# A change to a kernel

A Trainium2 kernel in raw Bass. Each change is traced through the code before it is run; then its result is given, and at the end why.

## The inputs

From the reference program:

~~~python
D_MODEL = 1024
BATCH = 1
SEQ = 256
DEPTH = 2
PLE_DIM = 256
EPS = 1e-6
CHUNK = 64
ROPE_THETA = 10000.0
RET_HEADS = 4
RET_DK = 128
RET_DV = 256
RET_QK = RET_HEADS * RET_DK
RET_V = RET_HEADS * RET_DV
GDN_HEADS = 8
GDN_DK = 128
GDN_DV = 128
GDN_QK = GDN_HEADS * GDN_DK
GDN_V = GDN_HEADS * GDN_DV
GDN_CONV_DIM = 2 * GDN_QK + GDN_V
CONV_WIDTH = 4
D_FF = 2816
N_EXPERTS = 8
TOP_K = 2
D_FF_EXPERT = 1408
N_DENSE = (DEPTH + 1) // 2
N_MOE = DEPTH // 2
OFF_RQ = RET_QK
OFF_RK = OFF_RQ + RET_QK
OFF_RV = OFF_RK + RET_V
OFF_RG = OFF_RV + RET_V
OFF_GQKV = OFF_RG + GDN_CONV_DIM
OFF_GZ = OFF_GQKV + GDN_V
OFF_GA = OFF_GZ + GDN_HEADS
OFF_GB = OFF_GA + GDN_HEADS
OFF_MG_RET = OFF_GB + D_MODEL
D_IN = OFF_MG_RET + D_MODEL
SPLIT_IDX = (OFF_RQ, OFF_RK, OFF_RV, OFF_RG, OFF_GQKV, OFF_GZ, OFF_GA, OFF_GB, OFF_MG_RET)
N_MIXERS = 2
N_A_LAYERS = (DEPTH + 1) // 2
N_B_LAYERS = DEPTH // 2
HG_EXPAND = 128
HG_HEADS = D_MODEL // HG_EXPAND
HG_KDIM = HG_EXPAND
HG_CHUNK = 32
def setup_inputs(seed=0):
    out = dict(first_inputs(seed))
    for name, value in second_inputs(seed + 1).items():
        if name != "x":
            out[name + "_2"] = value
    return out
def setup_inputs(seed=0):
    import zlib
    import numpy as np
    out = dict(_drawn_inputs(seed))
    spreads = {}
    factors = {'norm_ple': 8.0}
    for name, (base, spread) in spreads.items():
        noise = np.random.default_rng([zlib.crc32(name.encode()), seed]).standard_normal(out[name].shape)
        drawn = base * np.exp(spread * noise) if base else spread * noise
        out[name] = jnp.asarray(drawn.astype(out[name].dtype))
    for name, factor in factors.items():
        out[name] = (out[name] * factor).astype(out[name].dtype)
    return out
~~~

## The kernel

This version passes the check below. Parts that the changes do not touch are left out, as marked.

~~~python
from contextlib import ExitStack
import numpy as np
import concourse.bass as bass
from concourse import mybir
F32 = mybir.dt.float32
U32 = mybir.dt.uint32
I32 = mybir.dt.int32
ALU = mybir.AluOpType
ACT = mybir.ActivationFunctionType
AX = mybir.AxisListType.X
P = 128
T = 256
# ... lines 13 to 18 left out
GH = 8
HALF = 4
# ... lines 21 to 27 left out
HG_C = 32
# ... lines 29 to 32 left out
def shape_constants():
# ... lines 34 to 55 left out
    c["hg"] = ((i[:, None] <= i[None, :]) & (i[:, None] // HG_C == i[None, :] // HG_C)).astype(f)
# ... lines 57 to 77 left out
def host_layout(x):
# ... lines 79 to 84 left out
    for l in range(DEPTH):
# ... lines 86 to 91 left out
        b[f"alog{l}"] = np.broadcast_to(x["a_log"][l][None, :], (P, GH))
        b[f"dtb{l}"] = np.broadcast_to(x["dt_bias"][l][None, :], (P, GH))
# ... lines 94 to 101 left out
def build(nc, columns, ins, out, unit_freed):
    ctx = ExitStack()
    with ctx:
# ... lines 105 to 137 left out
        hsum, hms, hrs = small_tile(16), small_tile(16), small_tile(16)
# ... lines 139 to 151 left out
        psum_full = sem("psum_full")
        act_step, dve_step, pool_step = sem("act_step"), sem("dve_step"), sem("pool_step")
# ... lines 154 to 157 left out
        nat_ready, t_by_dve, t_by_act = sem("nat_ready"), sem("t_by_dve"), sem("t_by_act")
# ... lines 159 to 167 left out
        hn_sq, hn_ms, hn_rs = sem("hn_sq"), sem("hn_ms"), sem("hn_rs")
# ... lines 169 to 177 left out
        hg_q, hg_f, hg_lb, hg_ff, hg_ln, hg_b, hg_exp, hg_mul, hg_nat, hg_a, hg_s, hg_lo = (
            sem(n) for n in ("hg_q", "hg_f", "hg_lb", "hg_ff", "hg_ln", "hg_b", "hg_exp", "hg_mul", "hg_nat", "hg_a", "hg_s", "hg_lo"))
        at_v, at_s, at_p, at_t, at_o, at_lse, at_lo, at_part = (
            sem(n) for n in ("at_v", "at_s", "at_p", "at_t", "at_o", "at_lse", "at_lo", "at_part"))
        y_zero, gate_row, ple_out, plg_out, hg_v, hg_gt, tab_sin = (
            sem(n) for n in ("y_zero", "gate_row", "ple_out", "plg_out", "hg_v", "hg_gt", "tab_sin"))
# ... lines 184 to 209 left out
        def slab_list():
# ... lines 211 to 249 left out
            for l in range(DEPTH):
                if l % 2 == 0:
# ... lines 252 to 256 left out
                    halves("ho", ins["hgrn_w_out_2"][0])
# ... lines 258 to 350 left out
        def full(eng, name):
            eng.wait_ge(*full_at[name])
            return ps[slot_of[name]]
        def free(name):
            freed_now[name] = (name_of[id(last[0][0])], last[0][1])
# ... lines 356 to 359 left out
        def dstep(dve, i_):
            steps["dve"] += 1
            i_.then_inc(tick(dve_step), 1)
            dve.wait_ge(dve_step, steps["dve"])
# ... lines 364 to 377 left out
        def linear_t(pe, slab, unit, src=uT, first=None, early=False, between=None, ready=None):
            acc = take_unit(pe, unit)
            for half in range(2):
                if ready is not None:
                    ready(half)
# ... lines 383 to 392 left out
        def linear_t_tile(pe, acc, w, half, m, src, first=None):
# ... lines 394 to 697 left out
        def turn_pe(pe, name, src):
            pe.wait_ge(nat_ready, T_ORDER.index(name) + 1)
# ... lines 700 to 713 left out
        def halves_pe(pe, name, src, lo_ready, lo_n, slab, unit, dst, early=False):
# ... lines 715 to 729 left out
            pe.wait_ge(nat_ready, turned(name))
# ... lines 731 to 826 left out
        def rope_pool(pool, n, dst, cos, ready=None):
            pool.wait_ge(*((rope_in, n + 1) if ready is None else ready))
            pool.tensor_tensor(dst.rearrange("p (a t) -> p a t", a=4), rope_x[n % 2].rearrange("p (a t) -> p a t", a=4),
                               cos.unsqueeze(1).broadcast_to([P, 4, T]), ALU.mult).then_inc(tick(rope_cos), 1)
        def rope_dve(dve, n, dst, sin, half, scale=None, ready=None):
            dve.wait_ge(*((rope_in, n + 1) if ready is None else ready))
            if n:
                dve.wait_ge(rope_out, n)
            for a in (0, half):
                b = half - a
                i_ = dve.tensor_tensor(rope_tmp[a:a + half].rearrange("p (a t) -> p a t", a=4),
                                       rope_x[n % 2][b:b + half].rearrange("p (a t) -> p a t", a=4),
                                       sin[b:b + half].unsqueeze(1).broadcast_to([half, 4, T]), ALU.mult)
# ... lines 840 to 842 left out
            if scale is not None:
                dstep(dve, i_)
                d4 = dst.rearrange("p (a t) -> p a t", a=4)
                i_ = dve.tensor_tensor(d4, d4, scale.unsqueeze(1).broadcast_to([P, 4, T]), ALU.mult)
# ... lines 847 to 923 left out
        def mixer_tail_pe(pe, l):
# ... lines 925 to 949 left out
            for t in range(TT):
                acc = take_unit(pe, f"v{l}{t}")
                for n in range(GH):
# ... lines 953 to 957 left out
            pe.matmul(acc[:, 0:GH], triu, g0, start=True, stop=True)
            pe.matmul(acc[:, GH:2 * GH], ones, g0, start=True, stop=False)
            mm = pe.matmul(acc[:, GH:2 * GH], triu, g1, start=False, stop=True)
# ... lines 961 to 967 left out
            for j in range(2):
                linear_t(pe, f"wo{l}", f"wo{l}{j}", merged, early=bool(j),
                         ready=lambda half: pe.wait_ge(merged_out, 4 * l + 3 + half))
# ... lines 971 to 988 left out
        def solve_pe(pe, l, half):
            def spread(n):
                i = l * GH + n
# ... lines 992 to 998 left out
            def gram(n):
                i = l * GH + n
# ... lines 1001 to 1009 left out
            h0 = half * HALF
            spread(h0)
            for n in range(h0, h0 + HALF):
                if n + 1 < h0 + HALF:
                    spread(n + 1)
                gram(n)
                for i in range(2):
                    beside_pe(pe, l, 24 * half + 2 * (n - h0) + i)
# ... lines 1018 to 1046 left out
            for i in range(HALF):
                mm = pe.matmul(acc[:, i * P:(i + 1) * P], XT[:, i, :], vb[:, 0, (h0 + i) * P:(h0 + i + 1) * P],
# ... lines 1049 to 1052 left out
            for i in range(HALF):
# ... lines 1054 to 1057 left out
            for i in range(HALF):
                mm = pe.matmul(acc[:, i * P:(i + 1) * P], XT[:, HALF + i, :], vb[:, 1, (h0 + i) * P:(h0 + i + 1) * P],
# ... lines 1060 to 1063 left out
            for i in range(HALF):
# ... lines 1065 to 1070 left out
        def mixer_act(act, l):
# ... lines 1072 to 1124 left out
            for half in range(2):
                s = 2 * l + half
                for n in range(half * HALF, half * HALF + HALF):
                    i = l * GH + n
# ... lines 1129 to 1146 left out
            turn_lo_act(act, f"ogdn{l}", oT, col(f"gdn_gn{l}").broadcast_to([P, KT]))
# ... lines 1148 to 1184 left out
        def mixer_dve(dve, l):
# ... lines 1186 to 1208 left out
            def retention(what):
# ... lines 1210 to 1237 left out
                if n == RET_H - 1:
                    dve.nop().then_inc(tick(nat_ready), 1)
# ... lines 1240 to 1298 left out
            dve.tensor_tensor(g2(gx), ga, col(f"dtb{l}").unsqueeze(1).broadcast_to([P, TT, GH]), ALU.add).then_inc(tick(ab_x), 1)
# ... lines 1300 to 1308 left out
            i_ = dve.scalar_tensor_tensor(gbeta[:, :, 0:2].rearrange("p c t -> p t c"), g2(gx), -1.0,
                                     nea.unsqueeze(1).broadcast_to([P, TT, GH]), ALU.mult, ALU.mult)
# ... lines 1311 to 1317 left out
            for t in range(TT):
                unit = f"v{l}{t}"
                acc = full(dve, unit)
                i_ = dve.tensor_tensor(vb[:, t, :].rearrange("p (n c) -> p n c", c=P), acc[:, :].rearrange("p (n c) -> p n c", c=P),
                                       gbeta[:, :, 2 + t].unsqueeze(2).broadcast_to([P, GH, P]), ALU.mult)
# ... lines 1323 to 1331 left out
            turn_hi_dve(dve, f"ogdn{l}", oT, col(f"gdn_gn{l}").broadcast_to([P, KT]))
# ... lines 1333 to 1376 left out
        def solve_dve(dve, l, half):
            s = 2 * l + half
            h0 = half * HALF
            def decay(n):
# ... lines 1381 to 1384 left out
                dve.tensor_scalar(d[:, T:384], acc[:, P:T], gcn[:, GH + n:GH + n + 1], 0.0, ALU.subtract, ALU.min).then_inc(tick(dec_arg), 1)
                dve.tensor_tensor(kb[n % 2], cv[:, 8 + n, :], acc[:, 512:768], ALU.mult).then_inc(tick(kb_out), 1)
                free(unit)
            decay(h0)
            for n in range(h0, h0 + HALF):
                if n + 1 < h0 + HALF:
# ... lines 1391 to 1393 left out
                dve.wait_ge(dec_mask, 2 * (l * GH + n) + 2)
                dve.tensor_tensor(AT[:, n - h0, :], acc[:, 0:384], decS[n % 2], ALU.mult).then_inc(tick(a_out), 1)
                dve.tensor_tensor(QK[:, n - h0, :], acc[:, 512:896], decI[n % 2], ALU.mult).then_inc(tick(a_out), 1)
# ... lines 1397 to 1400 left out
            idb = ident.unsqueeze(1).broadcast_to([P, 8, P])
# ... lines 1402 to 1431 left out
            dve.nop().then_inc(tick(nat_ready if half else gdn_lo), 1)
        def head_norm_dve(dve, n, unit, gated, hsqr):
# ... lines 1434 to 1438 left out
            i_ = dve.tensor_tensor(hsqr.rearrange("p (n c) -> p n c", c=P), acc[:, :].rearrange("p (n c) -> p n c", c=P),
                                   hrs[:, 0:8].unsqueeze(2).broadcast_to([P, 8, P]), ALU.mult)
            dstep(dve, i_)
            free(unit)
            src = hsqr.rearrange("p (t n c) -> p t n c", n=4, c=P) if len(gated.shape) == 4 else hsqr.rearrange("p (n c) -> p n c", c=P)
            dstep(dve, dve.tensor_tensor(gated, gated, src, ALU.mult))
        def head_norm_pool(pool, n):
            pool.wait_ge(hn_ms, n + 1)
            pool.tensor_tensor(hrs[:, 0:8], hms[:, 0:8], mhalf[:, 0:8], ALU.pow).then_inc(tick(hn_rs), 1)
        def heads_pool(pool, n, k0, k1):
            pool.wait_ge(hn_ms, n + 1)
            pool.tensor_tensor(hrs[:, k0:k1], hms[:, k0:k1], mhalf[:, k0:k1], ALU.pow).then_inc(tick(hn_rs), 1)
        def mixer_pool(pool, l):
# ... lines 1452 to 1459 left out
            def spread(n):
                if l * GH + n >= 2:
                    pool.wait_ge(kb_out, l * GH + n - 1)
                pool.tensor_copy(bc[n % 2], gbeta[:, n, :].unsqueeze(2).broadcast_to([P, 4, P])).then_inc(tick(ab_bc), 1)
            spread(0)
            for half in range(2):
                s = 2 * l + half
                h0 = half * HALF
                for n in range(h0, h0 + HALF):
                    i = l * GH + n
                    if n + 1 < h0 + HALF:
# ... lines 1471 to 1476 left out
                pool.wait_ge(a_out, 2 * (l * GH + h0 + HALF))
                for lev in range(7):
# ... lines 1479 to 1482 left out
                    m = col(f"mg{lev}").unsqueeze(1).broadcast_to([P, HALF, P])
                    pool.tensor_tensor(CT[:, 0:HALF, :], AT[:, :, 0:P], m, ALU.mult)
                    pool.tensor_tensor(CT[:, HALF:8, :], AT[:, :, T:384], m, ALU.mult).then_inc(tick(c_out), 1)
                if half == 0:
                    spread(HALF)
# ... lines 1488 to 1619 left out
        def quad_up_dve(dve, name, e, g, before_last=None, after_last=None):
# ... lines 1621 to 1643 left out
            hg = hid_of(name, e, g).rearrange("p a t -> p (a t)")
            if name == "ffn1":
                dstep(dve, dve.tensor_tensor(sil[:, 0:n * T], sil[:, 0:n * T], both_t[:, 0:n * T], ALU.mult))
                i_ = dve.tensor_tensor(hid[g][:, 0:n, :], sil[:, 0:n * T].rearrange("p (a t) -> p a t", t=T),
                                       gateb[:, e:e + 1, :].broadcast_to([P, n, T]), ALU.mult)
            else:
                i_ = dve.tensor_tensor(hg, sil[:, 0:n * T], both_t[:, 0:n * T], ALU.mult)
# ... lines 1651 to 2223 left out
        def moe_dve(dve):
# ... lines 2225 to 2234 left out
            other, own = l2.unsqueeze(2).broadcast_to(full4), l2.unsqueeze(3).broadcast_to(full4)
            dve.tensor_tensor(four(gt4), other, own, ALU.is_gt)
            dstep(dve, dve.tensor_tensor(four(eq4), other, own, ALU.is_equal))
            low = col("low").rearrange("p (r e) -> p r e", e=EXPERTS).unsqueeze(1).broadcast_to(full4)
# ... lines 2239 to 2255 left out
            dstep(dve, dve.tensor_tensor(cmp8, key.unsqueeze(1).broadcast_to(full3), key.unsqueeze(2).broadcast_to(full3), ALU.is_gt))
            dstep(dve, dve.tensor_reduce(rank8, cmp8, AX, ALU.add))
            dstep(dve, dve.tensor_tensor(oh8, rank8.unsqueeze(1).broadcast_to(full3),
                                         col("order", 0, 8).unsqueeze(2).broadcast_to(full3), ALU.is_equal))
            dstep(dve, dve.tensor_tensor(ix8, oh8, col("order", 0, 8).unsqueeze(1).broadcast_to(full3), ALU.mult))
            dstep(dve, dve.tensor_reduce(ixs, ix8, AX, ALU.add))
            dve.tensor_copy(by_rank, ixs).then_inc(tick(rt_idx), 1)
            oh4 = oh8.unsqueeze(1).broadcast_to(full4)
            per_e = lambda x: x.rearrange("p (t e) -> p t e", t=TT).unsqueeze(2).broadcast_to(full4)
# ... lines 2265 to 2330 left out
        def moe_pool(pool):
            stat_pool(pool, "ffn1")
            pool.wait_ge(rt_l, 1)
            pool.tensor_copy(gbc, pg[:, :, 0:N_WIDE].unsqueeze(3).broadcast_to([P, TT, N_WIDE, P])).then_inc(tick(gate_b), 1)
# ... lines 2335 to 2393 left out
        def ple_dve(dve, l):
# ... lines 2395 to 2402 left out
            dve.tensor_tensor(plg[:, 0:4, :], acc[:, :].rearrange("p (k t) -> p k t", t=T),
                              rbs.unsqueeze(1).broadcast_to([P, 4, T]), ALU.mult).then_inc(tick(plg_raw), 1)
# ... lines 2405 to 2519 left out
        def post_dve(dve, name, following):
# ... lines 2521 to 2523 left out
            yg = yg_ffn if name in BLOCKED else yg_mix
            root_dve(dve, name)
            base = 4 * ["spost0", "spostf0", "spost1", "spostf1"].index(name)
            for i, (a, b) in enumerate(PARTS):
                c = slice(a * T, b * T)
                dve.wait_ge(y_out, base + i + 1)
                i_ = dve.tensor_tensor(yg[:, a:b, :], yg[:, a:b, :], rbs.unsqueeze(1).broadcast_to([P, b - a, T]), ALU.mult)
                dstep(dve, i_)
                dve.tensor_tensor(flat8(h)[:, c], flat8(h)[:, c], flat8(yg)[:, c], ALU.add).then_inc(tick(h_new), 1)
            if following is not None:
                n, sqb = SQ_ORDER.index(following), flat8(squares(following))
                dve.wait_ge(sq_done, 4 * n + 1)
                dstep(dve, dve.tensor_tensor(half_sum, sqb[:, 0:2 * T], sqb[:, 2 * T:4 * T], ALU.add))
                dve.tensor_tensor(sq_acc, half_sum[:, 0:T], half_sum[:, T:2 * T], ALU.add).then_inc(tick(sq_sum), 1)
        NC = T // HG_C
        hq = area(0, 2048).rearrange("p (k t) -> p k t", t=T)
        hk = area(2, 2048).rearrange("p (k t) -> p k t", t=T)
        hf = area(4, 2048).rearrange("p (k t) -> p k t", t=T)
        hv = area(6, 2048).rearrange("p (t d) -> p t d", t=TT)
        hg = area(8, 2048).rearrange("p (t d) -> p t d", t=TT)
        ki = area(10, 2048).rearrange("p (k t) -> p k t", t=T)
        ke = area(12, 2048).rearrange("p (k t) -> p k t", t=T)
        hb = area(14, 2048).rearrange("p (k t) -> p k t", t=T)
        kn = area(16, 2048).rearrange("p (t d) -> p t d", t=TT)
        aT = area(18, 2048).rearrange("p (t n c) -> p t n c", t=TT, c=P)
        S = [area(k, 1024).rearrange("p (n c) -> p n c", c=P) for k in (20, 2, 3, 4, 5, 14, 15, 21)]
        s_tmp = area(22, 1024).rearrange("p (n c) -> p n c", c=P)
        hsq2 = [area(23, 1024), area(10, 1024)]
        hcol = {4: 0, 5: 8, 6: 12}
        lasts = small_tile(GH * NC).rearrange("p (n c) -> p n c", c=NC)
        def final_pe(pe):
            pe.wait_ge(gsq_done, 1)
            stat_pe(pe, "final")
            spread_pe(pe, "smix0")
        def hgrn_pe(pe):
            quad_pe(pe, "hq", False, sums_ready=TQ_AT["smix0"], first="smix0", s1=area(22, 2048))
            quad_pe(pe, "hf", False)
            quad_pe(pe, "hv", True)
            quad_pe(pe, "hgt", True)
            pe.wait_ge(hg_mul, 6)
            for t in range(TT):
                acc = take_unit(pe, f"kn{t}")
                for n in range(GH):
                    mm = pe.transpose(acc[:, n * P:(n + 1) * P], ke[:, n, t * P:(t + 1) * P], ident)
                mm.then_inc(tick(psum_full), 1)
            for t in range(TT):
                acc = take_unit(pe, f"ha{t}")
                for n in range(GH):
                    c = slice(t * P, (t + 1) * P)
                    mm = pe.matmul(acc[:, n * P:(n + 1) * P], ki[:, n, c], hq[:, n, c], start=True, stop=True)
                mm.then_inc(tick(psum_full), 1)
            pe.wait_ge(hg_nat, 2)
            pe.wait_ge(hg_v, 1)
            def grow_state(c):
                t, r = c // 4, HG_C * (c % 4)
                acc_u = take_unit(pe, f"hu{c}", 2 + c % 2)
                for n in range(GH):
                    mm = pe.matmul(acc_u[:, n * P:(n + 1) * P], kn[r:r + HG_C, t, n * P:(n + 1) * P],
                                   hv[r:r + HG_C, t, n * P:(n + 1) * P], start=True, stop=True, tile_position=(r, 0))
                mm.then_inc(tick(psum_full), 1)
            def within(t):
                pe.wait_ge(hg_a, t + 1)
                acc = take_unit(pe, f"ho{t}", t)
                for n in range(GH):
                    pe.matmul(acc[:, n * P:(n + 1) * P], aT[:, t, n, :], hv[:, t, n * P:(n + 1) * P],
                              start=(n % 4 == 0), stop=True, skip_group_check=True)
            def across(c0, c1):
                t = c0 // 4
                acc = ps[slot_of[f"ho{t}"]]
                pe.wait_ge(hg_s, c1 - 1)
                for n in range(GH):
                    for c in range(c0, c1):
                        r = HG_C * (c % 4)
                        mm = pe.matmul(acc[r:r + HG_C, n * P:(n + 1) * P], hq[:, n, c * HG_C:(c + 1) * HG_C],
                                       S[c][:, n, :], start=False, stop=True, skip_group_check=True, tile_position=(0, r))
                current[0] = f"ho{t}"
                mm.then_inc(tick(psum_full), 1)
            within(0)
            grow_state(0)
            grow_state(1)
# ... lines 2604 to 2611 stand in the diff
            halves_pe(pe, "so0", hg, hg_lo, 1, "ho", "wo", oT, early=True)
            stat_pe(pe, "spost0")
        def hgrn_act(act):
            shift_act(act, "smix0", mod[:, 0:8])
            flat = lambda x, j: x[:, 4 * j:4 * j + 4, :].rearrange("p a t -> p (a t)")
            quad_snaps(act, "hq", snap_buffers(20))
            quad_done(act, "hq")
            for j in range(2):
                act.activation(flat(hq, j), flat(hq, j), ACT.Silu).then_inc(tick(hg_q), 1)
            quad_snaps(act, "hf", snap_buffers(20))
            quad_done(act, "hf")
            for j in range(2):
                act.activation(flat(hk, j), flat(hf, j), ACT.Sigmoid, scale=-1.0).then_inc(tick(hg_f), 1)
                act.activation(flat(hf, j), flat(hf, j), ACT.Sigmoid).then_inc(tick(hg_f), 1)
            quad_snaps(act, "hv", snap_buffers(20), ("P4", "P1"))
            for j in range(2):
                act.wait_ge(hg_ff, j + 1)
                act.activation(flat(hf, j), flat(hf, j), ACT.Ln).then_inc(tick(hg_ln), 1)
            quad_snaps(act, "hv", snap_buffers(20), ("P5", "P6"))
            for j in range(2):
                act.wait_ge(hg_b, 2 * j + 1)
                act.activation(flat(hf, j), flat(hb, j), ACT.Exp).then_inc(tick(hg_exp), 1)
                act.activation(flat(ki, j), flat(hb, j), ACT.Exp, scale=-1.0).then_inc(tick(hg_exp), 1)
                act.wait_ge(hg_b, 2 * j + 2)
                act.activation(flat(ke, j), flat(ke, j), ACT.Exp).then_inc(tick(hg_exp), 1)
            quad_snaps(act, "hgt", snap_buffers(20))
            quad_done(act, "hgt")
            act.activation(hg, hg, ACT.Silu).then_inc(tick(hg_gt), 1)
            for t in range(TT):
                act.activation(kn[:, t, :], full(act, f"kn{t}")[:, :], ACT.Copy).then_inc(tick(hg_nat), 1)
                free(f"kn{t}")
            for t in range(TT):
                act_sq = full(act, f"ho{t}")
                for part in ((0, 1024),) if t == 0 else ((0, 512), (512, 1024)):
                    act.activation(hsq2[t][:, part[0]:part[1]], act_sq[:, part[0]:part[1]], ACT.Square).then_inc(tick(hn_sq), 1)
            turn_lo_act(act, "so0", oT, col("hgng"))
            post_act(act, "spost0", ["wo0", "wo1"], grow)
        def hgrn_dve(dve):
            token_quad_dve(dve, "smix0")
            final_h_dve(dve)
            for part in (0, 1):
                quad_sums_dve(dve, "hq", part)
            dve.wait_ge(hg_lb, 2)
            dstep(dve, dve.reciprocal(lbr, lbe))
            dstep(dve, dve.tensor_tensor(lbr, lbe, lbr, ALU.mult))
            dstep(dve, dve.tensor_tensor(lbs, lbr, lbr, ALU.subtract))
            dstep(dve, dve.tensor_scalar(oml, lbs, -1.0, 1.0, ALU.mult, ALU.add))
            flat = lambda x, j: x[:, 4 * j:4 * j + 4, :].rearrange("p a t -> p (a t)")
            for part in (2, 3):
                quad_sums_dve(dve, "hq", part)
            dve.memset(aT.rearrange("p t n c -> p (t n c)"), 0.0)
            for which in ("11", "12", "21", "22"):
                quad_add_dve(dve, "hq", which, snap_buffers(20), hq)
            for part in range(4):
                quad_sums_dve(dve, "hf", part)
            for which in ("11", "12", "21", "22"):
                quad_add_dve(dve, "hf", which, snap_buffers(20), hf)
            for j in range(2):
                if j:
                    quad_sums_dve(dve, "hv", 0)
                dve.wait_ge(hg_f, 2 * j + 2)
                for n in range(4 * j, 4 * j + 4):
                    dve.tensor_scalar(hf[:, n, :], hf[:, n, :], oml[:, n:n + 1], lbs[:, n:n + 1], ALU.mult, ALU.add)
                    i_ = dve.tensor_scalar(hk[:, n, :], hk[:, n, :], oml[:, n:n + 1], None, ALU.mult)
                i_.then_inc(tick(hg_ff), 1)
            for part in (1, 2, 3):
                quad_sums_dve(dve, "hv", part)
            quad_add_dve(dve, "hv", "11", snap_buffers(20), hv)
            for j in range(2):
                dve.wait_ge(hg_ln, j + 1)
                for n in range(4 * j, 4 * j + 4):
                    i_ = dve.tensor_tensor_scan(hb[:, n, :], col("reset"), hf[:, n, :], 0.0, ALU.mult, ALU.add)
                i_.then_inc(tick(hg_b), 1)
                dve.wait_ge(hg_b, 2 * j + 1)
                bj = hb[:, 4 * j:4 * j + 4, :].rearrange("p n (c s) -> p (n c) s", s=HG_C)
                dve.tensor_tensor(ke[:, 4 * j:4 * j + 4, :].rearrange("p n (c s) -> p (n c) s", s=HG_C),
                                  bj[:, :, HG_C - 1:HG_C].broadcast_to([P, 4 * NC, HG_C]), bj, ALU.subtract).then_inc(tick(hg_b), 1)
            for which in ("12", "21", "22"):
                quad_add_dve(dve, "hv", which, snap_buffers(20), hv)
            dve.wait_ge(q_out, 4 * (quad_no["hv"] + 1))
            dve.nop().then_inc(tick(hg_v), 1)
            for part in range(4):
                quad_sums_dve(dve, "hgt", part)
            for j in range(2):
                dve.wait_ge(hg_exp, 3 * j + 1)
                dve.wait_ge(hg_q, j + 1)
                dve.tensor_copy(lasts[:, 4 * j:4 * j + 4, :], hf[:, 4 * j:4 * j + 4, :].rearrange("p n (c s) -> p n c s", s=HG_C)[:, :, :, HG_C - 1])
                dve.tensor_tensor(flat(hq, j), flat(hq, j), flat(hf, j), ALU.mult).then_inc(tick(hg_mul), 1)
                dve.wait_ge(hg_exp, 3 * j + 2)
                dve.tensor_tensor(flat(ki, j), flat(ki, j), flat(hk, j), ALU.mult).then_inc(tick(hg_mul), 1)
                dve.wait_ge(hg_exp, 3 * j + 3)
                dve.tensor_tensor(flat(ke, j), flat(ke, j), flat(hk, j), ALU.mult).then_inc(tick(hg_mul), 1)
            for which in ("11", "12", "21", "22"):
                quad_add_dve(dve, "hgt", which, snap_buffers(20), hg)
            for t in range(TT):
                unit = f"ha{t}"
                acc = full(dve, unit)
                m = col("hg").bitcast(U32).unsqueeze(1).broadcast_to([P, GH, P])
                dve.copy_predicated(aT[:, t], m, acc[:, :].rearrange("p (n c) -> p n c", c=P)).then_inc(tick(hg_a), 1)
                free(unit)
            def state(c):
                unit = f"hu{c}"
                acc = full(dve, unit)
                v = acc[:, :].rearrange("p (n c) -> p n c", c=P)
                if c == 0:
                    dve.tensor_copy(S[1], v).then_inc(tick(hg_s), 1)
                    free(unit)
                    dve.wait_ge(hg_s, 1)
                    return
                dstep(dve, dve.tensor_tensor(s_tmp, S[c], lasts[:, :, c:c + 1].broadcast_to([P, GH, P]), ALU.mult))
                dve.tensor_tensor(S[c + 1], s_tmp, v, ALU.add).then_inc(tick(hg_s), 1)
                free(unit)
                dve.wait_ge(hg_s, c + 1)
            def head_sums(n, t, h0, h1):
                k = hcol[n]
# ... lines 2727 to 2755 stand in the diff
            post_dve(dve, "spost0", "sffn0")
        PAIRS = GH // 2
        cos2, sin2 = area(24, T), area(24.25, T)
        ang, kf = area(24.5, T), area(24.75, T)
        posi = kf.bitcast(I32)
        aq, ak = ([area(6 * (g % 2) + o, 2048).rearrange("p (k t) -> p k t", t=T) for g in range(3)] for o in (0, 2))
        av = [area(6 * (g % 2) + 4, 2048).rearrange("p (t d) -> p t d", t=TT) for g in range(3)]
        ao = [area(12 + 2 * g, 2048).rearrange("p (t d) -> p t d", t=TT) for g in range(3)]
        xf_ = xn.rearrange("p t d -> p (t d)")
        nmx, zs, rz, wg = (xf_[:, 1536 + 48 * k:1584 + 48 * k] for k in range(4))
        mx3, wsum = (xf_[:, 1792 + 16 * k:1808 + 16 * k] for k in range(2))
        def w_pair(x, j):
            return x.rearrange("p (g n) -> p g n", g=3)[:, :, 4 * j:4 * j + 4]
        ss = [area(18, 768).rearrange("p (n c) -> p n c", n=2), area(21, 768).rearrange("p (n c) -> p n c", n=2)]
        pt = [xf_[:, 768 * k:768 * (k + 1)].rearrange("p (n c) -> p n c", n=2) for k in range(2)]
        PHASES = ("P4", "P1", "P2", "P5", "P6", "P3", "P7")
        def attention_order():
            def phases(g, which):
                order = ("P1", "P2", "P4") + PHASES[3:] if (g, which) == (0, 0) else PHASES
                return [("ph", g, which, p) for p in order]
            steps_ = [("s", 0), ("s", 1), ("t", 0), ("s", 2), ("t", 1), ("o", 0), ("s", 3), ("t", 2), ("o", 1), ("t", 3), ("o", 2), ("o", 3)]
            seq = phases(0, 0) + phases(0, 1) + phases(0, 2)
            beside = {0: {"P1": "s1", "P2": "t0", "P6": "s2 t1", "P3": "o0", "P7": "s3"},
                      1: {"P4": "t2", "P5": "o1", "P6": "t3", "P3": "o2", "P7": "o3"}}
            for g in range(2):
                seq.append(("s", g, 0, None))
                for which in range(2):
                    for step in phases(g + 1, which):
                        seq.append(step)
                        seq += [(w[0], g, int(w[1]), None) for w in beside[which].get(step[3], "").split()]
                for step in phases(g + 1, 2):
                    seq.append(step)
                    if g == 1 and step[3] in ("P5", "P3"):
                        seq.append(("s", 2, ("P5", "P3").index(step[3]), None))
            return seq + [(w, 2, pr, None) for w, pr in steps_[2:]]
        AT_SEQ = attention_order()
        at_sums = [area(16 + 0.5 * i, 512).rearrange("p (k t) -> p k t", t=P) for i in range(4)]
        at_snap = [area(k, 512) for k in (23, 23.5, 24.5, 25)]
        rope_pair = [v.rearrange("p (a t) -> p a t", t=T) for v in rope_x]
        def rope_ready(g, j):
            return q_out, 4 * quad_no[f"at{g}{j // 2}"] + 2 + 2 * (j % 2)
        ROPE0 = 2 * DEPTH
        def chunk_dst(g, j):
            return (aq, aq, ak, ak)[j][g][:, 4 * (j % 2):4 * (j % 2) + 4, :].rearrange("p a t -> p (a t)")
        def attn_pe(pe):
            stat_pe(pe, "smix1")
            quad_slot = 2 if slot_of["stsmix1"] < 2 else 0
            ready, slot = {}, [2 - quad_slot]
            def other_slot():
                slot[0] = 2 * (2 - quad_slot) + 1 - slot[0]
                return slot[0]
            for what, g, j, p in AT_SEQ:
                i = g * PAIRS + j
                if what == "ph":
                    if p == ("P1" if g + j == 0 else "P4"):
                        first = dict(first="smix1", s1=area(14, 2048), sums_ready=TQ_AT["smix1"]) if g + j == 0 else {}
                        ready = dict(quad_phases_pe(pe, f"at{g}{j}", j == 2, sums=at_sums, slots=(quad_slot + 1, quad_slot), **first))
                    ready[p]()
                elif what == "s":
                    pe.wait_ge(rope_out, ROPE0 + 4 * g + 4)
                    acc = take_unit(pe, f"as{g}{j}", other_slot())
                    for n in range(2):
                        q, k = aq[g][:, 2 * j + n, :], ak[g][:, 2 * j + n, :]
                        pe.matmul(acc[:, n * 512:n * 512 + P], q[:, 0:P], k[:, 0:P], start=True, stop=True)
                        mm = pe.matmul(acc[:, n * 512 + P:n * 512 + 384], q[:, P:T], k, start=True, stop=True)
                    mm.then_inc(tick(psum_full), 1)
                elif what == "t":
                    pe.wait_ge(at_p, i + 1)
                    acc = take_unit(pe, f"aw{g}{j}", other_slot())
                    for n in range(2):
                        for b in range(3):
                            mm = pe.transpose(acc[:, n * 512 + b * P:n * 512 + (b + 1) * P], ss[j % 2][:, n, b * P:(b + 1) * P], ident)
                    mm.then_inc(tick(psum_full), 1)
                else:
                    pe.wait_ge(at_t, i + 1)
                    pe.wait_ge(q_out, 4 * (quad_no[f"at{g}2"] + 1))
                    acc = take_unit(pe, f"ao{g}{j}", other_slot())
                    for n in range(2):
                        p_ = pt[j % 2][:, n, :]
                        v = av[g][:, :, (2 * j + n) * P:(2 * j + n + 1) * P]
# ... lines 2836 to 2874 left out
        def attn_dve(dve):
# ... lines 2876 to 2891 left out
            w4 = lambda x: x.rearrange("p (n t) -> p t n", t=TT).unsqueeze(3)
            pair_of = lambda x, j: x[:, :, j * 256:(j + 1) * 256].rearrange("p t (n c) -> p t n c", c=P)
            def pair_exponents(j):
# ... lines 2895 to 2899 left out
                dve.tensor_tensor(w_pair(wg, j), m.unsqueeze(1).broadcast_to([P, 3, 4]), w_pair(nmx, j),
                                  ALU.subtract).then_inc(tick(at_part), 1)
            def pair_weights(j):
# ... lines 2903 to 2915 left out
                dstep(dve, dve.tensor_tensor(w_pair(wg, j), w_pair(wg, j), s_.unsqueeze(1).broadcast_to([P, 3, 4]), ALU.mult))
                for g in range(2):
                    o = pair_of(ao[g], j)
                    i_ = dve.tensor_tensor(o, o, w4(wg[:, g * 16 + 4 * j:g * 16 + 4 * j + 4]).broadcast_to([P, TT, 2, P]), ALU.mult)
                dstep(dve, i_)
                dstep(dve, dve.tensor_tensor(pair_of(ao[0], j), pair_of(ao[0], j), pair_of(ao[1], j), ALU.add))
            def turn_rope(g, j):
                if g + j == 0:
                    dve.wait_ge(rope_tab, 1)
                rope_dve(dve, ROPE0 + 4 * g + j, chunk_dst(g, j), sin2, 32, ready=rope_ready(g, j))
            for what, g, j, p in AT_SEQ:
# ... lines 2927 to 2948 left out
                elif what == "s":
# ... lines 2950 to 2954 left out
                    m = col(f"at{g}").unsqueeze(1).broadcast_to([P, 2, 384])
# ... lines 2956 to 2966 left out
                elif what == "o":
# ... lines 2968 to 2975 left out
                    i_ = dve.tensor_tensor(dst, src, w4((wg if g == 2 else rz)[:, c:c + 4]).broadcast_to([P, TT, 2, P]), ALU.mult)
                    i_.then_inc(tick(at_o), 1)
                    free(unit)
                    if g == 2:
                        dve.wait_ge(at_o, 2 * PAIRS + j + 1)
                        i_ = dve.tensor_tensor(pair_of(ao[0], j), pair_of(ao[0], j), pair_of(ao[2], j), ALU.add)
                        if j % 2:
                            i_.then_inc(tick(nat_ready if j == 3 else at_lo), 1)
# ... lines 2984 to 3143 left out
def layout(inputs):
# ... lines 3145 to 3154 left out
    arrays["crow"] = np.ascontiguousarray(np.broadcast_to(x["c_2"], (P, D)))
# ... lines 3156 to 3159 left out
    arrays["pos"] = np.ascontiguousarray(np.broadcast_to(x["positions_2"], (P, T)))
# ... lines 3161 to 3176 left out
~~~

## The check

Each version is built for the chip and then run in the instruction-level simulator with its race detector on. The run must end, and the outputs must be finite and agree with the reference within bounds. A version can fail by a data race, a semaphore race, a deadlock, NaN or inf, wrong values, a read of memory that it has not written, or a refusal by the build. The simulator fills memory that was never written with NaN and refuses most reads of bytes that still belong to an earlier tile.

## Change 1, to the kernel above

~~~diff
--- before.py
+++ after.py
@@ -2604,8 +2604,9 @@
             within(1)
             for c in range(2, 4):
                 grow_state(c)
+            grow_state(4)
             across(1, 4)
-            for c in range(4, NC - 1):
+            for c in range(5, NC - 1):
                 grow_state(c)
             across(4, NC)
             next_slot[0] = 2
@@ -2727,29 +2728,32 @@
                 dve.wait_ge(hn_sq, n + 1)
                 dstep(dve, dve.tensor_reduce(hsum[:, k:k + h1 - h0], hsq2[t][:, h0 * P:h1 * P].rearrange("p (n c) -> p n c", c=P), AX, ALU.add))
                 dve.tensor_scalar(hms[:, k:k + h1 - h0], hsum[:, k:k + h1 - h0], 1.0 / P, EPS, ALU.mult, ALU.add).then_inc(tick(hn_ms), 1)
-            def head_gate(n, t, h0, h1, ready):
+            def head_gate(t, h0, h1):
+                if t + h0 == 0:
+                    dve.wait_ge(hg_gt, 1)
+                acc = full(dve, f"ho{t}")
+                return dve.tensor_tensor(hg[:, t, h0 * P:h1 * P], hg[:, t, h0 * P:h1 * P], acc[:, h0 * P:h1 * P], ALU.mult)
+            def head_scale(n, t, h0, h1, ready):
                 k = hcol[n]
                 dve.wait_ge(hn_rs, n + 1)
-                acc = full(dve, f"ho{t}")
-                heads = lambda x: x[:, h0 * P:h1 * P].rearrange("p (n c) -> p n c", c=P)
-                i_ = dve.tensor_tensor(heads(hsq2[t]), heads(acc), hrs[:, k:k + h1 - h0].unsqueeze(2).broadcast_to([P, h1 - h0, P]), ALU.mult)
-                dstep(dve, i_)
-                if h1 == GH:
-                    free(f"ho{t}")
-                dve.wait_ge(hg_gt, 1)
-                i_ = dve.tensor_tensor(hg[:, t, h0 * P:h1 * P], hg[:, t, h0 * P:h1 * P], hsq2[t][:, h0 * P:h1 * P], ALU.mult)
-                dstep(dve, i_)
+                gated = hg[:, t, h0 * P:h1 * P].rearrange("p (n c) -> p n c", c=P)
+                dstep(dve, dve.tensor_tensor(gated, gated, hrs[:, k:k + h1 - h0].unsqueeze(2).broadcast_to([P, h1 - h0, P]), ALU.mult))
                 if ready is not None:
                     dve.nop().then_inc(tick(ready), 1)
             for c in range(NC - 2):
                 state(c)
             head_sums(4, 0, 0, GH)
             state(NC - 2)
-            head_gate(4, 0, 0, GH, None)
+            dstep(dve, head_gate(0, 0, GH))
+            free("ho0")
+            head_scale(4, 0, 0, GH, None)
+            dstep(dve, head_gate(1, 0, HALF))
             head_sums(5, 1, 0, HALF)
             head_sums(6, 1, HALF, GH)
-            head_gate(5, 1, 0, HALF, hg_lo)
-            head_gate(6, 1, HALF, GH, nat_ready)
+            dstep(dve, head_gate(1, HALF, GH))
+            free("ho1")
+            head_scale(5, 1, 0, HALF, hg_lo)
+            head_scale(6, 1, HALF, GH, nat_ready)
             turn_hi_dve(dve, "so0", oT, col("hgng"))
             for part in range(2):
                 sums_dve(dve, "sffn0", 0, 0, part)
~~~

### Trace

1. The diff, in order.
 - Hunk 1, PE: `grow_state(4)` moves ahead of `across(1, 4)`, and the later loop becomes `range(5, NC - 1)`. It touches units `hu4` and `ho0`, and semaphores `psum_full` and `hg_s`.
 - Hunk 2a, DVE: `head_gate` becomes one multiply of `hg` by PSUM `acc`, waiting on `hg_gt` only when `t + h0 == 0`.
 - Hunk 2b, DVE: `head_scale` multiplies `hg` by `hrs` after `hn_rs`. `hsq2` is no longer overwritten.
 - Hunk 2c, call order: for t=0, sums, state(6), gate, free, scale. For t=1, gate low, sums 5, sums 6, gate high, free, scales.

2. Could moving `grow_state(4)` deadlock? T=256 and HG_C=32 give NC=8. `take_unit(pe, f"hu{c}", 2 + c % 2)` puts hu0, hu2, hu4 and hu6 in slot 2, and hu1, hu3 and hu5 in slot 3. hu4 needs hu2 freed. DVE `state(2)` reads hu2 and increments `hg_s` to 3, then frees it. That needs only hu0, hu1 and hu2, all issued earlier. `across(1, 4)` already waits for `hg_s` >= 3, so the new position waits for nothing later. hu5 then needs `state(3)`, which reads hu3, already issued. hu6 needs `state(4)`, which reads hu4. No cycle arises here.

3. Does the final across meet a cycle? `across(4, 8)` waits for `hg_s` >= 7, raised by `state(6)`. DVE reaches it after `head_sums(4, 0, 0, GH)`, which waits for `hn_sq` 5. ACT raises that from ho0, filled by `across(1, 4)`, which stands ahead of hu5 and hu6. The chain runs forward and closes.

4. Are counts or contents disturbed? `across` sets `current[0] = f"ho{t}"` just before its own increment, so the inserted unit does not label ho0's completion. For c=4, t=1 and r=0, so `kn` and `hv` rows 0-31 of t=1 are read. Both were covered by `hg_nat` 2 and `hg_v` 1 before any growth. ho0 is in slot 0 and hu4 in slot 2. A slot is 1024 fp32, two 2 KiB banks, so the start flags of hu4 cannot clear bits under ho0's open group.

5. Is the new arithmetic the same? The old form was hg * (ho * rs), and the new one is (hg * ho) * rs. `hrs` columns are 0:8, 8:12 and 12:16 for n=4, 5, 6, and the scale widths are 8, 4 and 4. `hg[:, t, ...]` is [P, 1024], and the rearranged slice has the broadcast's shape. The gate has one PSUM input and an SBUF output, which is legal for VectorE. Values agree up to rounding.

6. Does dropping later `hg_gt` waits expose `hg`? The first call has t + h0 = 0, so it waits for the single Silu over all of `hg`. Later gates follow on the same DVE queue after that wait. Each gate is passed through `dstep`, which waits for completion before a scale reads `hg`. The low signal `hg_lo` follows the scaled t=0 data and the scaled low half of t=1; the high half is signalled by `nat_ready`. This closes.

7. Is ho0's PSUM read separated from ACT? ACT squares all 1024 columns in one instruction and raises `hn_sq` to 5. `head_sums(4, ...)` executes `dve.wait_ge(hn_sq, n + 1)` = 5 before `head_gate(0, 0, GH)`. ACT's read is complete, so the gate and free are ordered after it.

8. What separates the engines on ho1? ACT executes `full(act, f"ho{t}")` and then Square over columns 0:512, incrementing `hn_sq` to 6 on completion. DVE now executes `dstep(dve, head_gate(1, 0, HALF))` before `head_sums(5, 1, 0, HALF)`. HALF=4 and P=128, so it reads `acc[:, 0:512]`, exactly the same bank on all four quadrants. Its only fresh wait is `full(dve, "ho1")`, the same PE completion that releases ACT. The wait for `hn_sq` 6 is one call too late.

9. Do preceding waits order it anyway? `head_scale(4, ...)` waits for `hn_rs` 5, which derives from `hn_ms` 5 and ACT's `hn_sq` 5. That proves only that the ho0 square has finished. Nothing on DVE proves the first ho1 square finished, and ACT waits on no DVE gate before starting it. Removing the old `head_gate(5, ...)` also removed its prior `hn_rs` 6 wait, which had transitively covered the square. Both reads can therefore begin on the completion of `across(4, 8)`.

10. Does it matter that both are reads? The Trainium skill's PSUM page states that different engines reading one bank and quadrant together collide, explicitly including ScalarE-read with VectorE-read, and that wrong data can result. Same values in memory therefore do not excuse the overlap. Whether the checker enforces a read against a read is not shown in the printed lines, which leaves real doubt.

11. Is the upper half exposed too? `head_gate(1, HALF, GH)` reads columns 512:1024 after `head_sums(6, ...)` has waited for `hn_sq` 7, after ACT's second square. During that square, DVE's low gate touches the other bank. `free("ho1")` follows every reader. Only the low half is open.

12. Weighing: the PE move, state recurrence, gate values and signals close. The remaining fault is the unordered ACT and DVE access to ho1's first bank, possible as soon as `across(4, 8)` completes. The forecast is a PSUM bank conflict, tempered by the chance that the checker tolerates concurrent reads.

Verdict before the run: it fails with a data race (chance of passing: 42 in 100).

### Result

The version failed with a data race.

~~~text
PsumBankConflict: PSUM bank conflict (core 0): Activation READ(ps1) and the earlier DVE READ(ps1) both use PSUM bank 2, partitions 0-31, and nothing orders them: the earlier instruction is DVE instruction #1151 and engine Activation is only synchronized with DVE instructions through #1148.
Prior Instruction I-14911 : DVE TensorTensor wait:S[psum_full]>=209 out=[dt.float32@work_set+9216:[[26624, 128], [1, 512]]] in=[dt.float32@work_set+9216:[[26624, 128], [1, 512]], dt.float32@ps1_set:[[1024, 128], [1, 512]]] op=AluOpType.mult  update:S[dve_step]++1
Current Instruction I-12105 : ACT Activation wait:S[psum_full]>=209 out=[dt.float32@work_set+10240:[[26624, 128], [1, 512]]] in=[dt.float32@ps1_set:[[1024, 128], [1, 512]], 0, 1, 0] func=ActivationFunctionType.Square  update:S[hn_sq]++1
~~~

## Trying a fix

Step 8 found this fault: the message's DVE instruction #1151 is `head_gate(1, 0, HALF)`, and the Activation raising `hn_sq` is the first ho1 square, both released by `psum_full` 209 on bank 2. The gate must follow the `hn_sq` 6 wait inside `head_sums(5, 1, 0, HALF)`.

~~~diff
--- before.py
+++ after.py
@@ -2748,6 +2748,6 @@
             free("ho0")
             head_scale(4, 0, 0, GH, None)
+            head_sums(5, 1, 0, HALF)
             dstep(dve, head_gate(1, 0, HALF))
-            head_sums(5, 1, 0, HALF)
             head_sums(6, 1, HALF, GH)
             dstep(dve, head_gate(1, HALF, GH))
~~~

`head_sums(5, 1, 0, HALF)` waits for `hn_sq` 6, so the first ho1 square is over before the low gate reads its bank; the second square uses the other bank. The high gate still follows `hn_sq` 7. The swap adds no tick and changes no count, and `free("ho1")` still follows every reader. What remains is a fault in the moved `grow_state(4)` or in left-out lines, which looks unlikely. Chance of passing: 92 in 100.

The patched version passed the check.

The run confirms that the reordered version passes; it was not run on a chip. The patch cures the fault: the `hn_sq` 6 wait that was already there now stands ahead of the low gate, and no wait is added. It gives up the low gate's place ahead of that wait, so the gate can no longer overlap the first `ho1` square. The moved `grow_state(4)` stays, and no run tested it alone.

## Why change 1 failed

The deciding rule is in the Trainium skill's PSUM page and the check enforces it: two engines on one bank and quadrant must be ordered, reads included. Before the change, `head_sums(5, 1, 0, HALF)` and `head_sums(6, 1, HALF, GH)` preceded every DVE read of `ho1`, so their waits held those reads back. That page reports wrong read data and `PSUM_COLLISION` on trn2 when such reads overlap, so a chip is exposed too. This kernel on a chip: not run.

The trace in hindsight. Step 8 decided it, with step 9 showing that `hn_rs` 5 proves only the `ho0` square. Step 9 names the removed `hn_rs` 6 wait; the old order also had the direct `hn_sq` 6 and 7 waits ahead of it. Its `hn_rs` chain rests partly on left-out lines. Step 10's open doubt is settled: the checker refuses READ against READ. The upper-half pair that step 11 closed keeps its order in the patched version, where `head_sums(6, ...)` still precedes the high gate.

To carry over. When a PSUM access moves ahead of a call, check whether that call carried the wait for another engine's access to the same bank and quadrant. Two engines' reads there, released by one matmul completion, conflict unless something else orders them.
